# A change to a kernel

A Trainium2 kernel in raw Bass. Each change is traced through the code before it is run; then its result is given, and at the end why.

## The inputs

From the reference program:

~~~python
D_MODEL = 1024
BATCH = 1
SEQ = 512
DEPTH = 2
CHUNK = 64
N_MIXERS = 2
EPS = 1e-6
A_HEADS = 16
A_HEAD_DIM = 64
A_KV_HEADS = 2
A_GROUP = A_HEADS // A_KV_HEADS
A_WINDOW = 128
A_WINDOW_CHUNKS = A_WINDOW // CHUNK
ROPE_THETA = 500000.0
ROPE_DIM = A_HEAD_DIM // 4
A_Q_COLS = A_HEADS * A_HEAD_DIM
A_KV_COLS = A_KV_HEADS * A_HEAD_DIM
A_IN_COLS = A_Q_COLS + 2 * A_KV_COLS
R_HEADS = 4
R_QK_DIM = D_MODEL // R_HEADS
R_V_DIM = 2 * D_MODEL // R_HEADS
R_ROT_BASE = 10000.0
R_QK_COLS = R_HEADS * R_QK_DIM
R_V_COLS = R_HEADS * R_V_DIM
R_IN_COLS = 2 * R_QK_COLS + 2 * R_V_COLS
D_FF = 2816
CONV_WIDTH = 3
N_A_LAYERS = (DEPTH + 1) // 2
N_B_LAYERS = DEPTH // 2
kernel_name = "hybrid_swa_sink_retention_convffn"
_drawn_inputs = setup_inputs
def setup_inputs(seed: int = 0) -> dict:
    key = jax.random.key(seed)
    ks = jax.random.split(key, 14)
    f32 = jnp.float32
    def w(k, shape, fan_in):
        return jax.random.normal(k, shape, f32) * (fan_in ** -0.5)
    return {
        "x": jax.random.normal(ks[0], (BATCH, SEQ, D_MODEL), f32),
        "norm1_g": 1.0 + 0.02 * jax.random.normal(ks[1], (DEPTH, D_MODEL), f32),
        "norm2_g": 1.0 + 0.02 * jax.random.normal(ks[2], (DEPTH, D_MODEL), f32),
        "attn_w_qkv": w(ks[3], (N_A_LAYERS, D_MODEL, A_IN_COLS), D_MODEL),
        "attn_w_o": w(ks[4], (N_A_LAYERS, A_Q_COLS, D_MODEL), A_Q_COLS),
        "attn_q_gain": 1.0 + 0.02 * jax.random.normal(ks[5], (N_A_LAYERS, A_HEAD_DIM), f32),
        "attn_k_gain": 1.0 + 0.02 * jax.random.normal(ks[6], (N_A_LAYERS, A_HEAD_DIM), f32),
        "attn_sinks": 0.5 * jax.random.normal(ks[7], (N_A_LAYERS, A_HEADS), f32),
        "ret_w_in": w(ks[8], (N_B_LAYERS, D_MODEL, R_IN_COLS), D_MODEL),
        "ret_w_o": w(ks[9], (N_B_LAYERS, R_V_COLS, D_MODEL), R_V_COLS),
        "ffn_w_up": w(ks[10], (DEPTH, D_MODEL, 2 * D_FF), D_MODEL),
        "ffn_conv_w": w(ks[11], (DEPTH, CONV_WIDTH, 1, 2 * D_FF), CONV_WIDTH),
        "ffn_conv_b": 0.01 * jax.random.normal(ks[12], (DEPTH, 2 * D_FF), f32),
        "ffn_w_down": w(ks[13], (DEPTH, D_FF, D_MODEL), D_FF),
    }
def setup_inputs(seed=0):
    import zlib
    import numpy as np
    out = dict(_drawn_inputs(seed))
    spreads = {}
    factors = {'attn_q_gain': 8.0,
     'attn_k_gain': 8.0,
     'attn_sinks': 8.0,
     'ffn_conv_b': 4.667,
     'norm2_g': 2.923}
    for name, (base, spread) in spreads.items():
        noise = np.random.default_rng([zlib.crc32(name.encode()), seed]).standard_normal(out[name].shape)
        drawn = base * np.exp(spread * noise) if base else spread * noise
        out[name] = __import__('jax').numpy.asarray(drawn.astype(out[name].dtype))
    for name, factor in factors.items():
        out[name] = (out[name] * factor).astype(out[name].dtype)
    return out
~~~

## The kernel

This version passes the check below. Parts that the changes do not touch are left out, as marked.

~~~python
from contextlib import ExitStack
import numpy as np
import concourse.bass as bass
from concourse import mybir
F32 = mybir.dt.float32
F32R = mybir.dt.float32r
ALU = mybir.AluOpType
ACT = mybir.ActivationFunctionType
AX = mybir.AxisListType
P = 128
D = 1024
S = 512
KT = D // P
PT = S // P
EPS = 1e-6
CHUNK = 64
# ... lines 17 to 19 left out
A_SCALE = A_DH ** -0.5
# ... lines 21 to 26 left out
D_FF = 2816
FT = D_FF // P
UW = 2048
KVC = 256
KV_ACT = 2
WARM_COLS = 256
WARM_MMS = 4
HALF = S // 2
QUAD = UW // 4
T1, T4, T2, T3 = range(4)
# ... lines 37 to 44 stand in the diff
PAIR_Q = 1
PAIR_WO = 3
PAIR_UP = (5, 38)
PAIR_DN = (5 + FT // 2, 38 + FT // 2)
PAIR_RET = PAIR_DN[0] + DN_PAIRS
assert PAIR_RET == 22 and PAIR_RET + 4 * R_HEADS == PAIR_UP[1]
C_DMAS = 6
NORM_A, NORM_F0, NORM_R, NORM_F1 = range(4)
SQ_BASE = (0, KT, 2 * KT, 3 * KT + R_HEADS * RV_T)
SQ_HEAD = 3 * KT
XE_WH, XE_WO, XE_DN0 = 0, KT, 2 * KT
# ... lines 56 to 64 left out
XB = S // XT
CROSS_F0, CROSS_HEAD, CROSS_F1 = 0, 1, R_HEADS
ROW_F0, ROW_R, ROW_HEAD, ROW_F1 = 0, 1, 2, 1 + R_HEADS
def trunk(nc, x_first, xT, w_kv, w_q, w_ao, w_up0, w_dn0, w_ret, w_up1, w_dn1, conv, gain_col, gain_rot, sinks,
          ident_d, rot_a, rot_r, decay, root_mem, out):
    ctx = ExitStack()
    with ctx:
        def sb(name, shape, dt=F32, scope=ctx):
            return scope.enter_context(nc.sbuf_tensor(name, shape, dt))
        def sem(name):
            return ctx.enter_context(nc.semaphore(name))
# ... lines 76 to 81 stand in the diff
        w_hi = sb("w_hi", [P, 2, UW], F32R)
        w_lo = sb("w_lo", [P, 2, UW], F32R)
        ngain = sb("ngain", [P, GAINS])
        cvec = sb("cvec", [P, 2, FT, 8])
        ident = sb("ident", [P, P])
# ... lines 87 to 96 left out
        part = sb("part", [P, 4, XB])
        sel_r = sb("sel_r", [P, XT], F32R)
        part_r = sb("part_r", [P, 4, XB], F32R)
        ps = ctx.enter_context(nc.psum_tensor("ps", [P, 8, S], F32))
# ... lines 101 to 139 left out
        g_hi = sb("g_hi", [P, FT, S], F32R, scope=ffn)
        g_lo = sb("g_lo", [P, FT, S], F32R, scope=ffn)
# ... lines 142 to 177 left out
        tail_ok = sem("tail_ok")
# ... lines 179 to 184 left out
        w_loaded = [sem("w_loaded0"), sem("w_loaded1")]
        w_hi_ok, w_lo_ok, w_used = sem("w_hi_ok"), sem("w_lo_ok"), sem("w_used")
# ... lines 187 to 193 left out
        xe_ok = sem("xe_ok")
# ... lines 195 to 200 left out
        pool_step = sem("pool_step")
        kt_done, kt_ok, qt_done, qt_ok = (sem(n) for n in ("kt_done", "kt_ok", "qt_done", "qt_ok"))
        s_done, mx_ok, nm_ok, dm_ok, ex_ok, den_ok, rd_ok, pn_ok = (sem(n) for n in (
            "s_done", "mx_ok", "nm_ok", "dm_ok", "ex_ok", "den_ok", "rd_ok", "pn_ok"))
        nsink_ok = sem("nsink_ok")
        pz_ok = sem("pz_ok")
        pt_done, pt_ok, pv_done, ahi_ok, alo_ok = (sem(n) for n in (
            "pt_done", "pt_ok", "pv_done", "ahi_ok", "alo_ok"))
        u_ok, yb_ok, y1_ok, y_ok, ge_ok, gp_ok, ghi_ok, glo_ok = (sem(n) for n in (
            "u_ok", "yb_ok", "y1_ok", "y_ok", "ge_ok", "gp_ok", "ghi_ok", "glo_ok"))
        csr_ok, rt_ok, rot_ok, qhi_ok, qlo_ok, vhi_ok, vlo_ok = (sem(n) for n in (
            "csr_ok", "rt_ok", "rot_ok", "qhi_ok", "qlo_ok", "vhi_ok", "vlo_ok"))
        rs_done, pf_ok, phi_ok, plo_ok, gx_ok, sg_ok = (sem(n) for n in (
            "rs_done", "pf_ok", "phi_ok", "plo_ok", "gx_ok", "sg_ok"))
        o_done, on_ok, ot_ok, ohi_ok, olo_ok = (sem(n) for n in (
            "o_done", "on_ok", "ot_ok", "ohi_ok", "olo_ok"))
        ngain_ok, tf_ok, thi_ok, tlo_ok = (sem(n) for n in ("ngain_ok", "tf_ok", "thi_ok", "tlo_ok"))
        sum_ok, prod_done, mhi_ok, mlo_ok, ac_ok, cd_ok = (sem(n) for n in (
            "sum_ok", "prod_done", "mhi_ok", "mlo_ok", "ac_ok", "cd_ok"))
# ... lines 220 to 225 stand in the diff
            return PAIR_DN[layer] + n // 2, n % 2
        def down_group(layer, j):
            return DN_GROUPS * layer + j
        def down_form(f):
            if f == T2:
# ... lines 231 to 236 stand in the diff
            return td_sum[:, {T1: 0, T3: 1, T4: 2}[f], :, :]
        def value_forms(i):
            return ((0, wide(0)), (0, wide(1)), (1, wide(0)))[i]
        block = ctx.enter_context(nc.Block())
        def t_f32(f):
            return (sg[:, 0:2, :], sg[:, 2:4, :], sg[:, 0:2, :], pf[:, :, :])[f].rearrange("p a s -> p (a s)")
        def quad(q, q1=None):
            return slice(q * QUAD, (q + 1 if q1 is None else q1) * QUAD)
# ... lines 245 to 250 left out
        def q_sums(eng, n):
            if n % PT < PT - 1:
                eng.wait_ge(tile_done, TD_QKV + 3 * (n // PT + 1) + n % PT + 1)
            else:
                eng.wait_ge(w_used, 2 * (n // PT + 2))
# ... lines 256 to 264 left out
        KT_BANK, TT_BANK, PV_BANK = 2, 4, 5
# ... lines 266 to 268 left out
        def kv_load(eng, k):
            if k < KT:
                s, cols = kv_cols(k)
# ... lines 272 to 279 left out
        def _(sp):
            def load(src, pair, s, cols):
                sp.wait_ge(w_lo_ok, 2 * pair + s - 1)
                sp.dma_start(raw[:, s, 0:cols], src).then_inc(w_loaded[s], 16)
# ... lines 284 to 306 left out
            def spread(row, which, crossed=True):
                sp.wait_ge(row_ok, row + 1)
                if crossed:
                    sp.dma_start(root_mem.rearrange("t (c j) -> (t c) j", j=XT), root[:, 0:XT]).then_inc(row_out, 16)
                else:
                    sp.dma_start(root_mem, root[0:PT, :]).then_inc(row_out, 16)
                sp.wait_ge(row_out, 16 * row + 16)
                sp.dma_start(rbc[:, which, :],
                             root_mem.rearrange("t p -> (t p)").unsqueeze(0).to_broadcast([P, S])).then_inc(row_in, 16)
            def mlp(layer, w_up, w_dn):
                for j in range(2):
                    for s in range(2):
                        load(w_up[2 * j + s], PAIR_UP[layer] + j, s, UW)
                spread(ROW_F1 if layer else ROW_F0, 0)
                with sp.Fori(2, FT // 2) as j:
# ... lines 322 to 338 stand in the diff
            for s in range(2):
                load(w_ret[4 + s], PAIR_RET + 2, s, UW)
            for s in range(2):
                load_after_gates(w_ret[6 + s], PAIR_RET + 3, s, 0)
            with sp.Fori(0, R_HEADS - 1) as h:
                for i in range(4):
                    for s in range(2):
                        w_unit = rows(w_ret, 8 * h + 2 * (4 + i) + s)
# ... lines 347 to 355 left out
            for m in range(KT - 1):
                sp.wait_ge(xe_ok, XE_DN1 + m + 1)
                sp.dma_start(out[m], x[:, m, :]).then_inc(o_out, 16)
# ... lines 359 to 362 left out
        def _(act):
            for k in range(KV_ACT):
                kv_load(act, k)
            def split(pair, s, cols):
                act.wait_ge(w_loaded[s], 16 * (pair + 1))
                act.wait_ge(w_used, 2 * pair + s - 1)
                nc.scalar.activation(w_hi[:, s, 0:cols], raw[:, s, 0:cols], ACT.Copy).then_inc(w_hi_ok, 1)
            def hi_part(norm, m):
                nc.scalar.activation(h_hi[:, m, :], x[:, m, :], ACT.Copy,
                                     scale=gain[:, norm, m:m + 1]).then_inc(h_hi_ok, 1)
# ... lines 373 to 391 left out
            for k in range(KT):
                s, cols = kv_cols(k)
# ... lines 394 to 525 left out
            def mlp(layer, last_layer):
                up, dn = PAIR_UP[layer], PAIR_DN[layer]
                def up_pair(j, s, cols, first=False):
# ... lines 529 to 533 left out
                    for ab in range(2):
                        act.wait_ge(u_ok, 2 * f + ab + 1)
                        c = cvec[:, layer, bass.ds(i, 1), 4 * ab + 2:4 * ab + 4].rearrange("p o f -> p (o f)")
                        nc.scalar.activation(y[:, ab, :], u[:, ab, 2:S + 2], ACT.Identity,
                                             scale=c[:, 0:1], bias=c[:, 1:2]).then_inc(yb_ok, 1)
# ... lines 539 to 543 left out
                    nc.scalar.activation(g_hi[:, bass.ds(i, 1), :].rearrange("p o f -> p (o f)"), gp[:, :],
                                         ACT.Copy).then_inc(ghi_ok, 1)
                for s in range(2):
                    up_pair(0, s, UW, first=True)
                with act.Fori(1, FT // 2 - 1) as j:
                    for s in range(2):
                        up_pair(j, s, UW)
                for s in range(2):
                    up_pair(FT // 2 - 1, s, AW)
                def form_hi(f):
                    hi = down_form(f)[0]
# ... lines 555 to 590 stand in the diff
                    split(PAIR_RET, 1, UW)
            mlp(0, False)
            def split_summed(n, pair, s):
                act.wait_ge(sum_ok, 4 * n + 1)
                split(pair, s, UW)
            def mid_hi(n, s, i):
                act.wait_ge(prod_done, 6 * n + i + 1)
                act.wait_ge(sum_ok, 4 * n + i + 2)
                nc.scalar.activation(w_hi[:, s, quad(i)], raw[:, s, quad(i)], ACT.Copy).then_inc(mhi_ok, 1)
            def copy_c11(n, c, bank):
                act.wait_ge(prod_done, 6 * n + 2)
                nc.scalar.activation(c[:, 0, 0:HALF], ps[:, bank, HALF:S], ACT.Copy).then_inc(ac_ok, 1)
            def copy_lower(n, c, bank):
                act.wait_ge(prod_done, 6 * n + 4)
                nc.scalar.activation(c[:, 1, :], ps[:, bank + 1, :], ACT.Copy).then_inc(ac_ok, 1)
            def copy_c12(n, c, bank):
                act.wait_ge(prod_done, 6 * n + 5)
                nc.scalar.activation(c[:, 0, HALF:S], ps[:, bank, 0:HALF], ACT.Copy).then_inc(ac_ok, 1)
            def value_mid_hi(h, i):
                s, cols = value_forms(i)
# ... lines 611 to 617 left out
            def qkvg(h, first, final=False):
# ... lines 619 to 633 left out
                if first:
# ... lines 635 to 638 left out
                    for t in range(PT):
                        nc.scalar.activation(v_hi[:, t, :], ps[:, 4 + t, :], ACT.Copy,
                                             scale=rcol[:, 0, t:t + 1]).then_inc(vhi_ok, 1)
# ... lines 642 to 650 left out
                else:
# ... lines 652 to 661 left out
                    for a in range(2):
                        done = nc.scalar.activation(rt[:, 2 * a:2 * a + 2, HALF:S],
# ... lines 664 to 744 left out
        def _(dve):
            def split(pair, s, cols):
                dve.wait_ge(w_hi_ok, 2 * pair + s + 1)
                nc.vector.tensor_tensor(w_lo[:, s, 0:cols], raw[:, s, 0:cols], w_hi[:, s, 0:cols].bitcast(F32),
                                        ALU.subtract).then_inc(w_lo_ok, 1)
# ... lines 750 to 753 left out
            def lo_static(norm, m):
                lo_tile(norm, m, x[:, m, :], h_hi[:, m, :], h_lo[:, m, :], gain[:, norm, m:m + 1])
# ... lines 756 to 983 left out
            def mlp(layer, last_layer):
                up, dn = PAIR_UP[layer], PAIR_DN[layer]
                td = (TD_UP0, TD_UP1)[layer]
                def up_pair(j, s, cols, first=False):
# ... lines 988 to 1016 left out
                    nc.vector.tensor_tensor(g_lo[gi].rearrange("p o f -> p (o f)"), gp[:, :],
                                            g_hi[gi].rearrange("p o f -> p (o f)").bitcast(F32),
                                            ALU.subtract).then_inc(glo_ok, 1)
# ... lines 1020 to 1024 left out
                for s in range(2):
                    up_pair(FT // 2 - 1, s, AW)
                xe = (XE_DN0, XE_DN1)[layer]
                def form_lo(i, f):
                    hi, lo = down_form(f)
                    dve.wait_ge(fhi_ok, 4 * layer + i + 1)
                    if f == T2:
                        nc.vector.scalar_tensor_tensor(lo, down_sum(f), -1.0, hi.bitcast(F32), ALU.mult,
# ... lines 1033 to 1038 stand in the diff
                                            ALU.subtract).then_inc(dml_ok, 1)
                def add_part(dst, bank, cols, done):
                    nc.vector.tensor_tensor(dst, ps[:, bank, cols], dst, ALU.add).then_inc(done, 1)
# ... lines 1042 to 1048 stand in the diff
                    if j == 0:
                        for i, f in enumerate((T1, T4, T2, T3)):
                            form_lo(i, f)
# ... lines 1052 to 1102 stand in the diff
            def rotary(p, s, h, first=False):
                dve.wait_ge(w_used, 2 * p + s + 1)
                if first:
                    dve.wait_ge(csr_ok, 2)
                if s == 1:
# ... lines 1108 to 1113 left out
            def rotated_lo(h, s):
                for i in range(2):
                    n = 2 * s + i
                    dve.wait_ge(qhi_ok, 4 * h + n + 1)
                    nc.vector.tensor_tensor(qk_lo[:, n, :], rt[:, 2 * i, :], qk_hi[:, n, :].bitcast(F32),
                                            ALU.subtract).then_inc(qlo_ok, 1)
            def sum_first(n, pair, s):
                dve.wait_ge(w_loaded[s], 16 * (pair + 1))
# ... lines 1122 to 1136 left out
            def value_mid_lo(h, i):
                s, cols = value_forms(i)
# ... lines 1139 to 1166 left out
            def sub_lower(n, pair, s, c, bank):
                dve.wait_ge(w_used, 2 * pair + s + 1)
                low = c[:, 1, :].rearrange("p (a s) -> p a s", s=HALF)
                nc.vector.scalar_tensor_tensor(low, ps[:, bank, 0:HALF].unsqueeze(1).to_broadcast([P, 2, HALF]), -1.0,
                                               low, ALU.mult, ALU.subtract).then_inc(cd_ok, 1)
            def turned(f):
# ... lines 1173 to 1185 left out
                for k in range(KT // 2):
                    k1 = k + KT // 2
                    if f == 0:
                        last = nc.vector.scalar_tensor_tensor(dst[:, k, :], x[:, k, 0:HALF], gain[:, NORM_R, k:k + 1],
                                                              pf_half(k), ALU.mult, ALU.subtract)
                    elif f == 1:
                        last = nc.vector.scalar_tensor_tensor(dst[:, k, :], x[:, k1, HALF:S],
                                                              gain[:, NORM_R, k1:k1 + 1], pf_half(k), ALU.mult,
                                                              ALU.subtract)
                    elif f == 2:
                        last = nc.vector.scalar_tensor_tensor(dst[:, k, :], x[:, k, 0:HALF],
# ... lines 1197 to 1199 left out
                    else:
                        last = nc.vector.scalar_tensor_tensor(dst[:, k, :], x[:, k1, 0:HALF],
# ... lines 1202 to 1318 left out
                def gated(m):
                    dve.wait_ge(sq_ok, SQ_HEAD + 4 * h + m + 1)
                    dve.wait_ge(sg_ok, 4 * h + m + 1)
                    nc.vector.tensor_tensor(rt[:, m, :], ps[:, m, :], sg[:, m, :], ALU.mult).then_inc(on_ok, 1)
# ... lines 1323 to 1409 left out
        def _(pool):
            steps = [0]
            def step(ins):
                steps[0] += 1
                ins.then_inc(pool_step, 1)
                pool.wait_ge(pool_step, steps[0])
# ... lines 1416 to 1445 left out
            def token_sums(layer):
                def part(src, half, base):
                    return src[:, base:base + KB, half * HALF:(half + 1) * HALF].bitcast(F32)
                def ready(tiles):
                    pool.wait_ge(glo_ok, FT * layer + tiles)
                b11 = sq.rearrange("p a (b s) -> p (a b) s", s=HALF)
                b12 = down_sum(T2)
                t1, t3, t4 = (down_sum(f) for f in (T1, T3, T4))
                tt = nc.gpsimd.tensor_tensor
# ... lines 1455 to 1459 left out
                tt(t1, b11, b12, ALU.subtract).then_inc(fs_ok, 1)
                ready(2 * KB + 3)
                step(tt(t3, part(g_hi, 1, KB), b12, ALU.subtract))
                ready(2 * KB + 4)
                tt(t3, t3, part(g_lo, 1, KB), ALU.add).then_inc(fs_ok, 1)
                ready(2 * KB + 5)
                pool.wait_ge(fs_ok, 4 * layer + 2)
                tt(b12, b11, t3, ALU.add).then_inc(fs_ok, 1)
                ready(2 * KB + 6)
                pool.wait_ge(fs_ok, 4 * layer + 3)
# ... lines 1470 to 1475 stand in the diff
                    last = nc.gpsimd.tensor_tensor(rotg[:, i, cs, :, :], rota[:, cs, :, :],
                                                   grot[:, i, cs, :].unsqueeze(1).to_broadcast([P, PT, A_ROT]),
                                                   ALU.mult)
            step(last)
            pool.wait_ge(kvar_ok, 1)
# ... lines 1481 to 1595 left out
        def _(pe):
# ... lines 1597 to 1600 left out
            def weights(s, c0, c1):
                return w_hi[:, s, c0:c1], w_lo[:, s, c0:c1]
            def hidden(k, c0=0, c1=S):
                return h_hi[:, k, c0:c1], h_lo[:, k, c0:c1]
            def unit(pair, s):
                pe.wait_ge(w_lo_ok, 2 * pair + s + 1)
# ... lines 1607 to 1859 left out
            def product(dst, s, q, moving, start, first_k=0, last_k=KT // 2):
                for k in range(first_k, last_k):
                    c = q * QUAD + k * P
                    st, mv = weights(s, c, c + P), moving(k)
                    last = k == KT // 2 - 1
                    nc.tensor.matmul(dst, st[0], mv[0], start=start and k == 0, stop=False, skip_group_check=True)
                    nc.tensor.matmul(dst, st[0], mv[1], start=False, stop=False, skip_group_check=True)
                    done = nc.tensor.matmul(dst, st[1], mv[0], start=False, stop=last, skip_group_check=True)
                return done
            def mlp(layer):
                up, dn = PAIR_UP[layer], PAIR_DN[layer]
                norm = (NORM_F0, NORM_F1)[layer]
                def up_pair(j, s, first=False):
                    f = FT * layer + 2 * j + s
                    unit(up + j, s)
                    for ab in range(2):
# ... lines 1876 to 1892 left out
                        last.then_inc(w_used if ab else tile_done, 1)
                for s in range(2):
                    up_pair(0, s, first=True)
                with pe.Fori(1, FT // 2) as j:
                    for s in range(2):
                        up_pair(j, s)
                xe = (XE_DN0, XE_DN1)[layer]
                def formed(f):
                    hi, lo = down_form(f)
                    return lambda k: (hi[:, k, :], lo[:, k, :])
# ... lines 1903 to 1910 stand in the diff
                    for e in range(2):
                        pair, s = down_unit(layer, j, e)
                        unit(pair, s)
                        for k in range(KD):
                            t = 2 * KB + k
                            if j == 0 and e == 0 and (k == 0 or t >= FT - 4):
                                pe.wait_ge(glo_ok, FT * layer + (FT - 4 if k == 0 else t + 1))
                            st = weights(s, k * P, (k + 1) * P)
                            nc.tensor.matmul(ps[:, bank + e, :], st[0], g_hi[:, t, :], start=k == 0, stop=False,
                                             skip_group_check=True)
                            nc.tensor.matmul(ps[:, bank + e, :], st[0], g_lo[:, t, :], start=False, stop=False,
                                             skip_group_check=True)
                            last = nc.tensor.matmul(ps[:, bank + e, :], st[1], g_hi[:, t, :], start=False,
                                                    stop=k == KD - 1, skip_group_check=True)
                        last.then_inc(w_used, 1)
                    pair, s = down_unit(layer, j, 2)
                    unit(pair, s)
                    both = ps[:, bank + 2, 0:HALF]
                    product(both, s, 0, gated(0, 0), True).then_inc(dp_done, 1)
                    product(ps[:, bank, 0:HALF], s, 1, gated(0, KB), False).then_inc(dp_done, 1)
                    if j == 0:
                        pe.wait_ge(flo_ok, 4 * (layer + 1))
# ... lines 1933 to 1947 stand in the diff
            def turned(i):
                return lambda k: (tT_hi[:, i, k, :], tT_lo[:, i, k, :])
            def value_product(bank, c0, s, q, tokens, start):
                for j in range(2):
                    for k in range(KT // 2):
                        c = (q * KT // 2 + k) * HALF
                        st, mv = tokens(k), weights(s, c, c + HALF)
                        st = [part[:, j * P:(j + 1) * P] for part in st]
# ... lines 1956 to 1959 left out
                        done = nc.tensor.matmul(dst, st[1], mv[0], start=False, stop=last, skip_group_check=True)
                return done
            def left(bank):
                return ps[:, bank, 0:HALF]
            def right(bank):
                return ps[:, bank, HALF:S]
            def first_three(n, s, bank):
                product(left(bank), s, 0, pure(0, 0), True).then_inc(prod_done, 1)
# ... lines 1968 to 2100 left out
            def project(h, p):
                def part(s, e, first_k, last_k):
                    for k in range(first_k, last_k):
                        if s == 0 and e == 0:
                            pe.wait_ge(olo_ok, 4 * h + k + 1)
                        c = (e * RV_T + k) * P
                        done = mm3(ps[:, e, :], weights(s, c, c + P), (o_hi[:, k, :], o_lo[:, k, :]),
                                   k == 0, k == RV_T - 1)
                    return done
# ... lines 2110 to 2128 left out
        return (np.arange(S, dtype=np.float32)[:, None] * inv[None, :]).astype(np.float64)
# ... lines 2130 to 2139 left out
    return np.eye(P, dtype=np.float32), rot_a, rot_r, decay.astype(np.float32)
def kernel(x, norm1_g, norm2_g, attn_w_qkv, attn_w_o, attn_q_gain, attn_k_gain, attn_sinks,
# ... lines 2142 to 2156 left out
    def stationary(w, kt, per):
        n = w.shape[1] // P
        return w.reshape(kt, P, n // per, per, P).transpose(2, 1, 3, 0, 4).reshape(n // per, P, per * kt * P)
    wqkv = A(attn_w_qkv)[0]
    arrays["w_kv"] = c(moving(wqkv[:, D:], KVC).transpose(1, 0, 2).reshape(P, KT * KVC))
    arrays["w_q"] = c(np.concatenate([moving(wqkv[:, 0:S], S), moving(wqkv[:, S:D], S)]))
    wao = A(attn_w_o)[0].reshape(2, 4, P, 2, 4, P)
    arrays["w_ao"] = c(wao.transpose(0, 3, 2, 4, 1, 5).reshape(4, P, UW))
    for layer in range(2):
        wu = A(ffn_w_up)[layer].reshape(KT, P, 2, FT, P)
# ... lines 2167 to 2174 stand in the diff
    units = []
    for h in range(R_HEADS + 1):
        if h < R_HEADS:
            units += [stationary(wr[:, i * D + h * R_QK:i * D + (h + 1) * R_QK], KT, 2) for i in range(2)]
        if h > 0:
            units.append(stationary(wo[(h - 1) * R_V:h * R_V], RV_T, 4))
# ... lines 2181 to 2209 left out
~~~

## The check

Each version is built for the chip and then run in the instruction-level simulator with its race detector on. The run must end, and the outputs must be finite and agree with the reference within bounds. A version can fail by a data race, a semaphore race, a deadlock, NaN or inf, wrong values, a read of memory that it has not written, or a refusal by the build. The simulator fills memory that was never written with NaN and refuses most reads of bytes that still belong to an earlier tile.

## Change 1, to the kernel above

~~~diff
--- before.py
+++ after.py
@@ -37,8 +37,16 @@
 KB = KT // 2
 KD = FT - 2 * KB
 AW = KD * P
+KR = FT - 4 * KB
+RW = 2 * KR * P
 DN_GROUPS = KT // 2
 DN_PAIRS = 3 * DN_GROUPS // 2
+DOUBLE = ((False, True, True, False), (False, True, True, True))
+BLOCKS = [0]
+PRODUCTS = [0]
+for _double in DOUBLE[0] + DOUBLE[1]:
+    BLOCKS.append(BLOCKS[-1] + (2 if _double else 1))
+    PRODUCTS.append(PRODUCTS[-1] + (12 if _double else 6))
 GAINS = 4 * KT
 FRONT = 2 * GAINS
 PAIR_KV = 0
@@ -76,6 +84,10 @@
         gain_x = sb("gain_x", [P, FRONT + KT * S])
         gain = gain_x[:, FRONT - GAINS:FRONT].rearrange("p (n k) -> p n k", k=KT)
         x = gain_x[:, FRONT:FRONT + KT * S].rearrange("p (k s) -> p k s", s=S)
+        hs = ExitStack()
+        sb("hs_h", [P, KT, S], scope=hs)
+        h_sum = sb("h_sum", [P, KT, S], scope=hs)
+        hs.close()
         h_hi = sb("h_hi", [P, KT, S], F32R)
         h_lo = sb("h_lo", [P, KT, S], F32R)
         raw = sb("raw", [P, 2, UW])
@@ -220,6 +232,7 @@
         vs_ok, vp_done, vmh_ok, vml_ok, va_ok, vd_ok = (sem(n) for n in (
             "vs_ok", "vp_done", "vmh_ok", "vml_ok", "va_ok", "vd_ok"))
         fs_ok, fhi_ok, flo_ok = sem("fs_ok"), sem("fhi_ok"), sem("flo_ok")
+        ns_ok, nhi_ok, nlo_ok = sem("ns_ok"), sem("nhi_ok"), sem("nlo_ok")
         ds_ok, dp_done, dmh_ok, dml_ok, dx_ok = (sem(n) for n in ("ds_ok", "dp_done", "dmh_ok", "dml_ok", "dx_ok"))
         def down_unit(layer, j, i):
             n = 3 * j + i
@@ -231,6 +244,17 @@
                 return g_hi[:, 0:KB, HALF:S], g_lo[:, 0:KB, HALF:S]
             i = {T1: 0, T3: 1, T4: 2}[f]
             return td_hi[:, i, :, :], td_lo[:, i, :, :]
+        def down_cols(layer, j, i):
+            if DOUBLE[layer][j]:
+                return UW if i else RW
+            return UW if i == 2 else AW
+        def next_blocks(src, f):
+            i = {T1: 0, T3: 1, T4: 2, T2: 3}[f]
+            return src[:, 2 * i:2 * i + 2, :].rearrange("p k (a s) -> p (k a) s", s=HALF)
+        def next_form(f):
+            return next_blocks(h_hi, f), next_blocks(h_lo, f)
+        def next_sum(f):
+            return next_blocks(h_sum, f)
         def down_sum(f):
             if f == T2:
                 return g_sum[:, 0:KB, HALF:S]
@@ -322,17 +346,23 @@
                     for s in range(2):
                         load(rows(w_up, 2 * j + s), PAIR_UP[layer] + j, s, UW)
                 for j in range(DN_GROUPS):
+                    n = BLOCKS[down_group(layer, j)]
                     for i in range(3):
                         pair, s = down_unit(layer, j, i)
-                        if i == 1 and j > 0:
-                            sp.wait_ge(dml_ok, 3 * down_group(layer, j))
-                            sp.dma_start(raw[:, s, 0:AW], w_dn[3 * j + i][:, 0:AW]).then_inc(w_loaded[s], 16)
+                        cols = down_cols(layer, j, i)
+                        unit = w_dn[3 * j + i][:, 0:cols]
+                        if j > 0 and i == 1:
+                            load_after_blocks(unit, s, cols, n)
+                        elif j > 0 and i == 0 and DOUBLE[layer][j - 1]:
+                            load_after_blocks(unit, s, cols, n - 1)
                         else:
-                            load(w_dn[3 * j + i][:, 0:UW if i == 2 else AW], pair, s, UW if i == 2 else AW)
+                            load(unit, pair, s, cols)
+            def load_after_blocks(src, s, cols, n):
+                sp.wait_ge(dml_ok, 3 * n)
+                sp.dma_start(raw[:, s, 0:cols], src).then_inc(w_loaded[s], 16)
             mlp(0, w_up0, w_dn0)
             load(w_ret[0], PAIR_RET, 0, UW)
-            sp.wait_ge(dml_ok, 3 * DN_GROUPS)
-            sp.dma_start(raw[:, 1, :], w_ret[1]).then_inc(w_loaded[1], 16)
+            load_after_blocks(w_ret[1], 1, UW, BLOCKS[DN_GROUPS])
             for s in range(2):
                 load(w_ret[2 + s], PAIR_RET + 1, s, UW)
             spread(ROW_R, 0, crossed=False)
@@ -555,36 +585,63 @@
                     act.wait_ge(fs_ok, 4 * layer + {T1: 1, T3: 2, T4: 4, T2: 4}[f])
                     nc.scalar.activation(hi, down_sum(f), ACT.Copy,
                                          scale=-1.0 if f == T2 else 1.0).then_inc(fhi_ok, 1)
-                def down_mid_hi(n, s, i):
-                    act.wait_ge(dp_done, 6 * n + i + 1)
+                def next_hi(f):
+                    act.wait_ge(ns_ok, 4 * layer + {T1: 1, T3: 2, T2: 3, T4: 4}[f])
+                    nc.scalar.activation(next_form(f)[0], next_sum(f), ACT.Copy,
+                                         scale=-1.0 if f == T2 else 1.0).then_inc(nhi_ok, 1)
+                def down_mid_hi(n, s, i, products):
+                    act.wait_ge(dp_done, products)
                     act.wait_ge(ds_ok, 4 * n + i + 2)
                     nc.scalar.activation(w_hi[:, s, quad(i)], raw[:, s, quad(i)], ACT.Copy).then_inc(dmh_ok, 1)
                 def next_operand(m):
                     act.wait_ge(xe_ok, XE_DN0 + m + 1)
                     hi_part(NORM_R, m)
                     square(SQ_BASE[NORM_R], m, x[:, m, :])
+                def split_following(j):
+                    if j + 1 < DN_GROUPS:
+                        split(*down_unit(layer, j + 1, 0), down_cols(layer, j + 1, 0))
+                    elif not last_layer:
+                        split(PAIR_RET, 0, UW)
                 def down(j):
-                    n = down_group(layer, j)
+                    g = down_group(layer, j)
+                    n, done = BLOCKS[g], PRODUCTS[g]
                     if j == 0:
                         act.wait_ge(glo_ok, FT * (layer + 1))
                         for f in (T1, T4, T2, T3):
                             form_hi(f)
                     else:
-                        if not last_layer:
-                            next_operand(2 * j - 2)
-                            next_operand(2 * j - 1)
                         split(*down_unit(layer, j, 1), AW)
+                        act.wait_ge(xe_ok, XE_DN0 + 2 * j)
+                        for m in range(2 * j):
+                            next_operand(m)
                     act.wait_ge(ds_ok, 4 * n + 1)
                     pair, s = down_unit(layer, j, 2)
                     split(pair, s, UW)
-                    if j + 1 < DN_GROUPS:
-                        split(*down_unit(layer, j + 1, 0), AW)
-                    elif not last_layer:
-                        split(PAIR_RET, 0, UW)
+                    if j == 0:
+                        next_hi(T1)
+                        next_hi(T3)
+                    split_following(j)
                     for i in range(3):
-                        down_mid_hi(n, s, i)
+                        down_mid_hi(n, s, i, done + i + 1)
+                    if j == 0:
+                        next_hi(T2)
+                        next_hi(T4)
+                def down_double(j):
+                    g = down_group(layer, j)
+                    n, done = BLOCKS[g], PRODUCTS[g]
+                    (pair_a, a), (pair_b, b) = down_unit(layer, j, 1), down_unit(layer, j, 2)
+                    act.wait_ge(ds_ok, 4 * n + 1)
+                    split(pair_a, a, UW)
+                    act.wait_ge(ds_ok, 4 * (n + 1) + 1)
+                    split(pair_b, b, UW)
+                    for i in range(3):
+                        down_mid_hi(n, a, i, done + i + 1)
+                    down_mid_hi(n + 1, b, 0, done + 5)
+                    split_following(j)
+                    down_mid_hi(n + 1, b, 1, done + 9)
+                    down_mid_hi(n + 1, b, 2, done + 9)
                 for j in range(DN_GROUPS):
-                    down(j)
+                    (down_double if DOUBLE[layer][j] else down)(j)
                 if not last_layer:
                     next_operand(KT - 2)
                     next_operand(KT - 1)
@@ -1033,6 +1090,32 @@
                                                        ALU.subtract).then_inc(flo_ok, 1)
                     else:
                         nc.vector.tensor_tensor(lo, down_sum(f), hi.bitcast(F32), ALU.subtract).then_inc(flo_ok, 1)
+                def next_lo(i, f):
+                    hi, lo = next_form(f)
+                    dve.wait_ge(nhi_ok, 4 * layer + i + 1)
+                    if f == T2:
+                        nc.vector.scalar_tensor_tensor(lo, next_sum(f), -1.0, hi.bitcast(F32), ALU.mult,
+                                                       ALU.subtract).then_inc(nlo_ok, 1)
+                    else:
+                        nc.vector.tensor_tensor(lo, next_sum(f), hi.bitcast(F32), ALU.subtract).then_inc(nlo_ok, 1)
+                def block_first(n, pair, s):
+                    dve.wait_ge(w_loaded[s], 16 * (pair + 1))
+                    nc.vector.tensor_tensor(raw[:, s, quad(2)], raw[:, s, quad(2)], raw[:, s, quad(3)],
+                                            ALU.add).then_inc(ds_ok, 1)
+                def block_others(n, pair, s):
+                    dve.wait_ge(w_lo_ok, 2 * pair + s + 1)
+                    nc.vector.tensor_tensor(raw[:, s, quad(0)], raw[:, s, quad(0)], raw[:, s, quad(2)],
+                                            ALU.add).then_inc(ds_ok, 1)
+                    dve.wait_ge(ds_ok, 4 * n + 2)
+                    nc.vector.tensor_tensor(raw[:, s, quad(1)], raw[:, s, quad(1)], raw[:, s, quad(0)],
+                                            ALU.add).then_inc(ds_ok, 1)
+                    nc.vector.tensor_tensor(raw[:, s, quad(2)], raw[:, s, quad(0)], raw[:, s, quad(3)],
+                                            ALU.subtract).then_inc(ds_ok, 1)
+                def split_following(j):
+                    if j + 1 < DN_GROUPS:
+                        split(*down_unit(layer, j + 1, 0), down_cols(layer, j + 1, 0))
+                    elif not last_layer:
+                        split(PAIR_RET, 0, UW)
                 def down_mid_lo(n, s, i):
                     dve.wait_ge(dmh_ok, 3 * n + i + 1)
                     nc.vector.tensor_tensor(w_lo[:, s, quad(i)], raw[:, s, quad(i)], w_hi[:, s, quad(i)].bitcast(F32),
@@ -1042,7 +1125,8 @@
                 def sub_part(dst, bank, cols, done):
                     nc.vector.tensor_tensor(dst, dst, ps[:, bank, cols], ALU.subtract).then_inc(done, 1)
                 def down(j):
-                    n = down_group(layer, j)
+                    g = down_group(layer, j)
+                    n, done = BLOCKS[g], PRODUCTS[g]
                     bank = 0 if j % 2 else 4
                     x1, x2 = x[:, 2 * j, :], x[:, 2 * j + 1, :]
                     left, right = slice(0, HALF), slice(HALF, S)
@@ -1052,51 +1136,87 @@
                     else:
                         split(*down_unit(layer, j, 1), AW)
                     pair, s = down_unit(layer, j, 2)
-                    dve.wait_ge(w_loaded[s], 16 * (pair + 1))
-                    nc.vector.tensor_tensor(raw[:, s, quad(2)], raw[:, s, quad(2)], raw[:, s, quad(3)],
-                                            ALU.add).then_inc(ds_ok, 1)
+                    block_first(n, pair, s)
                     split(pair, s, UW)
-                    dve.wait_ge(w_lo_ok, 2 * pair + s + 1)
-                    nc.vector.tensor_tensor(raw[:, s, quad(0)], raw[:, s, quad(0)], raw[:, s, quad(2)],
-                                            ALU.add).then_inc(ds_ok, 1)
-                    dve.wait_ge(ds_ok, 4 * n + 2)
-                    nc.vector.tensor_tensor(raw[:, s, quad(1)], raw[:, s, quad(1)], raw[:, s, quad(0)],
-                                            ALU.add).then_inc(ds_ok, 1)
-                    nc.vector.tensor_tensor(raw[:, s, quad(2)], raw[:, s, quad(0)], raw[:, s, quad(3)],
-                                            ALU.subtract).then_inc(ds_ok, 1)
-                    dve.wait_ge(dp_done, 6 * n + 1)
+                    block_others(n, pair, s)
+                    if j == 0:
+                        next_lo(0, T1)
+                        next_lo(1, T3)
+                    dve.wait_ge(dp_done, done + 1)
                     add_part(x1[:, left], bank + 2, left, dx_ok)
-                    if j + 1 < DN_GROUPS:
-                        split(*down_unit(layer, j + 1, 0), AW)
-                    elif not last_layer:
-                        split(PAIR_RET, 0, UW)
+                    split_following(j)
                     for i in range(3):
                         down_mid_lo(n, s, i)
-                    dve.wait_ge(dp_done, 6 * n + 3)
+                    dve.wait_ge(dp_done, done + 3)
                     add_part(x1[:, right], bank + 3, left, dx_ok)
                     sub_part(x2[:, right], bank + 3, left, dx_ok)
-                    dve.wait_ge(dp_done, 6 * n + 5)
-                    dve.wait_ge(dx_ok, 5 * n + 2)
+                    dve.wait_ge(dp_done, done + 5)
+                    dve.wait_ge(dx_ok, 5 * g + 2)
                     add_part(x1[:, right], bank + 2, left, dx_ok)
-                    dve.wait_ge(dp_done, 6 * n + 4)
-                    dve.wait_ge(dx_ok, 5 * n + 3)
+                    dve.wait_ge(dp_done, done + 4)
+                    dve.wait_ge(dx_ok, 5 * g + 3)
                     add_part(x2, bank + 1, slice(0, S), dx_ok)
-                    dve.wait_ge(dp_done, 6 * n + 6)
-                    dve.wait_ge(dx_ok, 5 * n + 4)
+                    dve.wait_ge(dp_done, done + 6)
+                    dve.wait_ge(dx_ok, 5 * g + 4)
                     add_part(x1, bank, slice(0, S), xe_ok)
                     dve.wait_ge(w_used, 2 * pair + s + 1)
-                    dve.wait_ge(dx_ok, 5 * n + 5)
+                    dve.wait_ge(dx_ok, 5 * g + 5)
                     if last_layer and j == DN_GROUPS - 1:
                         sub_part(x2[:, left], bank + 2, left, xe_ok)
                         sub_part(x2[:, right], bank + 2, left, tail_ok)
                     else:
                         nc.vector.tensor_tensor(x2[:, left], x2[:, left], ps[:, bank + 2, left], ALU.subtract)
                         sub_part(x2[:, right], bank + 2, left, xe_ok)
-                    if not last_layer:
-                        lo_static(NORM_R, 2 * j)
-                        lo_static(NORM_R, 2 * j + 1)
+                    if not last_layer and j == DN_GROUPS - 1:
+                        for m in range(KT):
+                            lo_static(NORM_R, m)
+                def down_double(j):
+                    g = down_group(layer, j)
+                    n, done = BLOCKS[g], PRODUCTS[g]
+                    (pair_a, a), (pair_b, b) = down_unit(layer, j, 1), down_unit(layer, j, 2)
+                    bank = 0 if j % 2 else 4
+                    x1, x2 = x[:, 2 * j, :], x[:, 2 * j + 1, :]
+                    left, right = slice(0, HALF), slice(HALF, S)
+                    block_first(n, pair_a, a)
+                    split(pair_a, a, UW)
+                    if j == 1:
+                        next_lo(2, T2)
+                        next_lo(3, T4)
+                    block_others(n, pair_a, a)
+                    block_first(n + 1, pair_b, b)
+                    split(pair_b, b, UW)
+                    block_others(n + 1, pair_b, b)
+                    down_mid_lo(n, a, 0)
+                    dve.wait_ge(dp_done, done + 5)
+                    add_part(x1[:, left], bank + 2, left, dx_ok)
+                    down_mid_lo(n, a, 1)
+                    down_mid_lo(n, a, 2)
+                    dve.wait_ge(dp_done, done + 6)
+                    add_part(x1[:, right], bank + 3, left, dx_ok)
+                    sub_part(x2[:, right], bank + 3, left, dx_ok)
+                    for i in range(3):
+                        down_mid_lo(n + 1, b, i)
+                    split_following(j)
+                    dve.wait_ge(dp_done, done + 10)
+                    dve.wait_ge(dx_ok, 5 * g + 3)
+                    add_part(x2, bank + 1, slice(0, S), dx_ok)
+                    dve.wait_ge(dp_done, done + 11)
+                    dve.wait_ge(dx_ok, 5 * g + 4)
+                    nc.vector.tensor_tensor(x1[:, right], ps[:, bank + 2, left], x1[:, right], ALU.add)
+                    nc.vector.tensor_tensor(x2[:, left], x2[:, left], ps[:, bank + 2, left], ALU.subtract)
+                    sub_part(x2[:, right], bank + 2, left, dx_ok)
+                    dve.wait_ge(dp_done, done + 12)
+                    dve.wait_ge(dx_ok, 5 * g + 5)
+                    add_part(x1, bank, slice(0, S), xe_ok)
+                    dve.wait_ge(w_used, 2 * pair_b + b + 1)
+                    if last_layer and j == DN_GROUPS - 1:
+                        sub_part(x2[:, left], bank + 3, right, xe_ok)
+                        sub_part(x2[:, right], bank + 3, right, tail_ok)
+                    else:
+                        nc.vector.tensor_tensor(x2[:, left], x2[:, left], ps[:, bank + 3, right], ALU.subtract)
+                        sub_part(x2[:, right], bank + 3, right, xe_ok)
                 for j in range(DN_GROUPS):
-                    down(j)
+                    (down_double if DOUBLE[layer][j] else down)(j)
                 if not last_layer:
                     split(PAIR_RET, 1, UW)
             mlp(0, False)
@@ -1470,6 +1590,22 @@
                 step(tt(t4, part(g_hi, 0, KB), b12, ALU.subtract))
                 ready(2 * KB + 7)
                 tt(t4, t4, part(g_lo, 0, KB), ALU.add).then_inc(fs_ok, 1)
+                base = 2 * KB
+                b12 = next_sum(T2)
+                t1, t3, t4 = (next_sum(f) for f in (T1, T3, T4))
+                ready(base + 2 * KB)
+                pool.wait_ge(fs_ok, 4 * layer + 4)
+                step(tt(b11, part(g_hi, 0, base), part(g_lo, 0, base), ALU.add))
+                pool.wait_ge(w_used, 2 * PAIR_DN[layer])
+                step(tt(b12, part(g_hi, 1, base), part(g_lo, 1, base), ALU.add))
+                tt(t1, b11, b12, ALU.subtract).then_inc(ns_ok, 1)
+                step(tt(t3, part(g_hi, 1, base + KB), b12, ALU.subtract))
+                tt(t3, t3, part(g_lo, 1, base + KB), ALU.add).then_inc(ns_ok, 1)
+                pool.wait_ge(ns_ok, 4 * layer + 2)
+                tt(b12, b11, t3, ALU.add).then_inc(ns_ok, 1)
+                pool.wait_ge(ns_ok, 4 * layer + 3)
+                step(tt(t4, part(g_hi, 0, base + KB), b12, ALU.subtract))
+                tt(t4, t4, part(g_lo, 0, base + KB), ALU.add).then_inc(ns_ok, 1)
             pool.wait_ge(c_in, 16 * C_DMAS)
             for i in range(2):
                 for cs in range(2):
@@ -1903,8 +2039,61 @@
                 def gated(half, base):
                     cols = slice(half * HALF, (half + 1) * HALF)
                     return lambda k: (g_hi[:, base + k, cols], g_lo[:, base + k, cols])
+                def next_formed(f):
+                    hi, lo = next_form(f)
+                    return lambda k: (hi[:, k, :], lo[:, k, :])
+                def down_double(j):
+                    g = down_group(layer, j)
+                    n = BLOCKS[g]
+                    bank = 0 if j % 2 else 4
+                    if j >= 2:
+                        pe.wait_ge(xe_ok, xe + 2 * (j - 1))
+                    (pair_a, a), (pair_b, b) = down_unit(layer, j, 1), down_unit(layer, j, 2)
+                    pair, s = down_unit(layer, j, 0)
+                    unit(pair, s)
+                    for e in range(2):
+                        for k in range(KR):
+                            t = 4 * KB + k
+                            st = weights(s, (e * KR + k) * P, (e * KR + k + 1) * P)
+                            nc.tensor.matmul(ps[:, bank + e, :], st[0], g_hi[:, t, :], start=k == 0, stop=False,
+                                             skip_group_check=True)
+                            nc.tensor.matmul(ps[:, bank + e, :], st[0], g_lo[:, t, :], start=False, stop=False,
+                                             skip_group_check=True)
+                            last = nc.tensor.matmul(ps[:, bank + e, :], st[1], g_hi[:, t, :], start=False,
+                                                    stop=k == KR - 1, skip_group_check=True)
+                    last.then_inc(w_used, 1)
+                    c11, c12 = ps[:, bank, 0:HALF], ps[:, bank, HALF:S]
+                    c21, both = ps[:, bank + 1, 0:HALF], ps[:, bank + 2, 0:HALF]
+                    two, low = ps[:, bank + 3, 0:HALF], ps[:, bank + 3, HALF:S]
+                    unit(pair_a, a)
+                    product(both, a, 0, gated(0, 0), True).then_inc(dp_done, 1)
+                    product(c11, a, 1, gated(0, KB), False).then_inc(dp_done, 1)
+                    product(two, a, 2, formed(T1), True).then_inc(dp_done, 1)
+                    product(c21, a, 3, formed(T4), False).then_inc(dp_done, 1)
+                    unit(pair_b, b)
+                    product(both, b, 0, gated(0, 2 * KB), False).then_inc(dp_done, 1)
+                    if j == 1:
+                        pe.wait_ge(nlo_ok, 4 * (layer + 1))
+                    product(two, b, 2, next_formed(T1), False).then_inc(dp_done, 1)
+                    pe.wait_ge(dml_ok, 3 * n + 1)
+                    pe.wait_ge(dx_ok, 5 * g + 1)
+                    product(both, a, 0, formed(T2), False).then_inc(dp_done, 1)
+                    pe.wait_ge(dml_ok, 3 * n + 2)
+                    product(c12, a, 1, gated(1, KB), False).then_inc(dp_done, 1)
+                    pe.wait_ge(dml_ok, 3 * n + 3)
+                    pe.wait_ge(dx_ok, 5 * g + 3)
+                    product(low, a, 2, formed(T3), True).then_inc(w_used, 1)
+                    product(c11, b, 1, gated(0, 3 * KB), False).then_inc(dp_done, 1)
+                    product(c21, b, 3, next_formed(T4), False).then_inc(dp_done, 1)
+                    pe.wait_ge(dml_ok, 3 * (n + 1) + 1)
+                    product(both, b, 0, next_formed(T2), False).then_inc(dp_done, 1)
+                    pe.wait_ge(dml_ok, 3 * (n + 1) + 2)
+                    product(c12, b, 1, gated(1, 3 * KB), False).then_inc(dp_done, 1)
+                    pe.wait_ge(dml_ok, 3 * (n + 1) + 3)
+                    product(low, b, 2, next_formed(T3), False).then_inc(w_used, 1)
                 def down(j):
-                    n = down_group(layer, j)
+                    g = down_group(layer, j)
+                    n = BLOCKS[g]
                     bank = 0 if j % 2 else 4
                     if j >= 2:
                         pe.wait_ge(xe_ok, xe + 2 * (j - 1))
@@ -1933,15 +2122,15 @@
                     product(ps[:, bank + 3, 0:HALF], s, 2, formed(T1), True).then_inc(dp_done, 1)
                     product(ps[:, bank + 1, 0:HALF], s, 3, formed(T4), False).then_inc(dp_done, 1)
                     pe.wait_ge(dml_ok, 3 * n + 1)
-                    pe.wait_ge(dx_ok, 5 * n + 1)
+                    pe.wait_ge(dx_ok, 5 * g + 1)
                     product(both, s, 0, formed(T2), False).then_inc(dp_done, 1)
                     pe.wait_ge(dml_ok, 3 * n + 2)
                     product(ps[:, bank, HALF:S], s, 1, gated(1, KB), False).then_inc(dp_done, 1)
                     pe.wait_ge(dml_ok, 3 * n + 3)
-                    pe.wait_ge(dx_ok, 5 * n + 4)
+                    pe.wait_ge(dx_ok, 5 * g + 4)
                     product(both, s, 2, formed(T3), False).then_inc(w_used, 1)
                 for j in range(DN_GROUPS):
-                    down(j)
+                    (down_double if DOUBLE[layer][j] else down)(j)
             mlp(0)
             def pure(half, base):
                 return lambda k: hidden(base + k, half * HALF, (half + 1) * HALF)
@@ -2167,8 +2356,15 @@
         wu_arr = c(wu.transpose(3, 1, 2, 0, 4).reshape(FT, P, UW))
         wd = A(ffn_w_down)[layer].reshape(FT, P, DN_GROUPS, 2, P)
         wd_arr = np.zeros((DN_GROUPS, 3, P, UW), np.float32)
-        wd_arr[:, 0:2, :, 0:AW] = wd[2 * KB:].transpose(2, 3, 1, 0, 4).reshape(DN_GROUPS, 2, P, AW)
-        wd_arr[:, 2] = wd[:2 * KB].transpose(2, 1, 3, 0, 4).reshape(DN_GROUPS, P, UW)
+        for j in range(DN_GROUPS):
+            two = wd[:, :, j]
+            if DOUBLE[layer][j]:
+                wd_arr[j, 0, :, 0:RW] = two[4 * KB:].transpose(1, 2, 0, 3).reshape(P, RW)
+                wd_arr[j, 1] = two[:2 * KB].transpose(1, 2, 0, 3).reshape(P, UW)
+                wd_arr[j, 2] = two[2 * KB:4 * KB].transpose(1, 2, 0, 3).reshape(P, UW)
+            else:
+                wd_arr[j, 0:2, :, 0:AW] = two[2 * KB:].transpose(2, 1, 0, 3).reshape(2, P, AW)
+                wd_arr[j, 2] = two[:2 * KB].transpose(1, 2, 0, 3).reshape(P, UW)
         wd_arr = wd_arr.reshape(3 * DN_GROUPS, P, UW)
         arrays[f"w_up{layer}"], arrays[f"w_dn{layer}"] = wu_arr, wd_arr
     wr, wo = A(ret_w_in)[0], A(ret_w_o)[0]
~~~

### Trace

1. Hunks in order.
 - Constants: `KR`, `RW`, `DOUBLE`, `BLOCKS`, `PRODUCTS`.
 - Allocation: scope `hs` with `hs_h` and `h_sum`, closed before `h_hi` and `h_lo`.
 - Semaphores `ns_ok`, `nhi_ok`, `nlo_ok`; helpers `down_cols`, `next_blocks`, `next_form`, `next_sum`.
 - SP: down loads wait on `dml_ok` through `load_after_blocks`.
 - ACT: `next_hi`, `split_following`, `down_double`; `next_operand` moved to a later group.
 - DVE: `next_lo`, `block_first`, `block_others`, `down_double`; `lo_static` moved to the last group.
 - Pool: a second set of token sums in `h_sum`.
 - PE: `down_double` on four banks, `down` with group and block indices.
 - Host: `wd_arr` layout per group.

2. Constants. KB=4, FT=22, KR=6, RW=1536, AW=1792. `BLOCKS` = 0,1,3,5,6,7,9,11,13 and `PRODUCTS` = 0,6,18,30,36,42,54,66,78. PE `down` raises `dp_done` 6 times. `down_double` raises it for a0, a1, a2, a3, b0, b2, a0', a1', b1, b3, b0', b1', which is 12. `w_used` rises 3 times per group in both forms. `ds_ok` is 4 and `dml_ok` 3 per block. `dx_ok` is 5 per group in both forms. The counts close.

3. Raw slots. In group 1 the units are 3 (slot 1), 4 (slot 0) and 5 (slot 1). Unit 4 waits `dml_ok` 3, the end of block 0, which held slot 0. Unit 6 (slot 0) waits 3*(3-1)=6, the end of block 1, which is unit 4. Unit 7 waits 9, the end of unit 5's block. Unit 9 waits 12 and unit 10 waits 15, matching blocks 3 and 4. `w_ret[1]` waits 18 = 3*6. The remaining loads replace slots split only once, so `w_lo_ok` covers them. Closed.

4. ACT and DVE in `down_double(1)`: can they block each other? ACT splits b after `ds_ok` 4*(n+1)+1, which DVE reaches after `w_hi_ok` of a. ACT's `split_following` waits for a's last product; PE needs `dml_ok` 3n+3 and `dx_ok` 5g+3 first. DVE issues both before `down_mid_lo(n + 1, b, i)`. The load for that split waits only for a's block to end. `down_mid_hi(n + 1, b, 1, done + 9)` then follows PE's b1. No cycle appears.

5. Banks in `down_double`. `two` starts bank+3, and `low` starts it again over `HALF:S`. The Trainium skill, on PSUM, says that a first matmul clears the written-bits of the whole bank in the quadrants written, not the data. `two` is complete by then (a2 and b2), and `pe.wait_ge(dx_ok, 5 * g + 3)` means DVE has read it. `both` is rewritten after `dx_ok` 5g+1. At done+10, +11 and +12 DVE reads bank+1, bank+2 and bank while PE writes other banks. No collision appears.

6. Overwriting `h_hi`. Before writing b12, Pool waits `pool.wait_ge(w_used, 2 * PAIR_DN[layer])`, so PE has finished the up products that read `h_hi` and `h_lo`. ACT's `next_hi` follows through `ns_ok`. The next norm's `hi_part` waits `xe_ok` XE_DN0+6, after group 2's last product, so PE has finished `next_formed`. DVE's `lo_static` now comes in group 3, after the same point. Closed.

7. Addresses of `h_sum`. `hs_h` and `h_sum` are each [P, 8, 512] of 4 bytes. `hs.close()` frees them, and `h_hi` and `h_lo` of equal size take the space in the same order. So `h_sum` lies on `h_lo`, and `next_sum(f)` on the bytes of `next_form(f)[1]`. Thus each `next_lo` writes over its own sum in place. Question: has every other reader of that sum finished?

8. T1: t1 is written and raises `ns_ok` to 1; only ACT and DVE read it, and DVE waits `nhi_ok` 1. Closed.

9. T2: Pool reads b12 for `step(tt(t4, part(g_hi, 0, base + KB), b12, ALU.subtract))` after `ns_ok` 3. DVE's `next_lo(2, T2)` comes in group 1 after `split(pair_a, a, UW)`, which waits on ACT's split of a. ACT issues that after `next_hi(T4)`, which waited `ns_ok` 4. So Pool's read has finished. Closed.

10. T3 in layer 0. Pool: `tt(t3, t3, part(g_lo, 1, base + KB), ALU.add).then_inc(ns_ok, 1)` makes `ns_ok` 2. Then come `pool.wait_ge(ns_ok, 4 * layer + 2)` and `tt(b12, b11, t3, ALU.add).then_inc(ns_ok, 1)`, which reads t3 and only on completion makes `ns_ok` 3.
 ACT: `next_hi(T3)` waits `T3: 2`, reads t3 and makes `nhi_ok` 2.
 DVE: `next_lo(1, T3)` waits `nhi_ok` 2 and writes `lo` over block pair 1 of `h_lo`, the bytes of t3.
 The chain to DVE carries `ns_ok` 2 only.

11. Does another wait bring `ns_ok` 3 to DVE? In `down(0)` DVE has by then waited on `fhi_ok`, `w_loaded`, `w_hi_ok`, `w_lo_ok`, `ds_ok` and `nhi_ok`. ACT's waits for 3 and 4 stand at the end of its `down(0)`, after the mids, so they do not precede `nhi_ok` 2. PE does not wait on the sums before this point; its `nlo_ok` wait is in group 1. Nothing orders Pool's read of t3 before DVE's write. The first set of sums escapes this because there ACT forms T3 after T4 and T2, which wait for `fs_ok` 4.

12. Can the two overlap in time? Both Pool's add and ACT's copy are released by `ns_ok` 2, over 1024 elements per partition. The Trainium skill, on GPSIMD, puts a two-input add at about 2.6 cycles per element, over 2 µs here. For ScalarE it gives 0.833 ns per element plus about 186 ns, near 1 µs. DVE's wait can thus be met while Pool still reads t3. If the values are damaged, b12 takes low parts in place of sums; but the unordered pair exists on any schedule.

13. Remaining places. b11 in `sq` is rewritten after `fs_ok` 4, past the earlier b11 reads, and later ACT squares come after ACT's `ns_ok` 4 wait. The new Pool operands are fp32 in SBUF. The host layout matches the PE indices: `(e * KR + k) * P` against [e, k], and quadrants by (row half, e). These close.

14. Weighing. Counts, slots, banks and the waits between engines hold. The single fault is in step 10: DVE overwrites t3 through `h_lo` while Pool's `tt(b12, b11, t3, ALU.add)` may still read it, with no semaphore between. It is met in layer 0, group 0, before any output. The forecast is a data race in SBUF.

Verdict before the run: it fails with a data race (chance of passing: 6 in 100).

### Result

The version failed with a data race.

~~~text
RaceCondition: Single-core race (core 0)
WRITE(h_lo) without proper synchronization with prior op READ(h_sum) which is Pool instruction #109, but this WRITE is only synchronized with Pool instructions through #108.
Prior Instruction I-4095 :  PL TensorTensor wait:S[ns_ok]>=2 out=[dt.float32@h_sum_set+3072:[[4096, 128], [1, 1024]]] in=[dt.float32@sq_set:[[1024, 128], [1, 1024]], dt.float32@h_sum_set+1024:[[4096, 128], [1, 1024]]] op=AluOpType.add  update:S[ns_ok]++1
Current Instruction I-2499 : DVE TensorTensor wait:S[nhi_ok]>=2 out=[dt.float32r@h_lo_set+1024:[[4096, 128], [1, 1024]]] in=[dt.float32@h_sum_set+1024:[[4096, 128], [1, 1024]], dt.float32@h_hi_set+1024:[[4096, 128], [1, 1024]]] op=AluOpType.subtract  update:S[nlo_ok]++1
~~~

## Trying a fix

Step 10 found this. `ns_ok`>=2 in the message is Pool's add reading t3 at `h_sum` offset 1024; `nhi_ok`>=2 is DVE's `next_lo(1, T3)` writing `h_lo` there. `T3: 3` makes ACT, hence `nhi_ok` 2, carry that add's completion, in both layers.

~~~diff
--- before.py
+++ after.py
@@ -587,5 +587,5 @@
                                          scale=-1.0 if f == T2 else 1.0).then_inc(fhi_ok, 1)
                 def next_hi(f):
-                    act.wait_ge(ns_ok, 4 * layer + {T1: 1, T3: 2, T2: 3, T4: 4}[f])
+                    act.wait_ge(ns_ok, 4 * layer + {T1: 1, T3: 3, T2: 3, T4: 4}[f])
                     nc.scalar.activation(next_form(f)[0], next_sum(f), ACT.Copy,
                                          scale=-1.0 if f == T2 else 1.0).then_inc(nhi_ok, 1)
~~~

Pool raises `ns_ok` 3 only when its add has read t3, so DVE's write now follows through ACT. Pool needs nothing from ACT between 2 and 3, so no cycle arises, and no count changes. T2 and T4 stay guarded by ACT's wait for 4 before unit a's split. The remaining risk is a second fault in the double groups' waits or in left-out lines; the recounted slots, banks and counts hold. Chance of passing: 85 in 100.

The patched version passed the check.

The run confirms that `T3: 3` is enough for this check; the patched version was not run on a chip. The patch cures the fault: `nhi_ok` 2 now follows Pool's last read of t3. It gives up the overlap of ACT's copy of t3 with Pool's add. A DVE wait for `ns_ok` `4 * layer + 3` before `next_lo(1, T3)` would by the code keep it, but was not tried.

## Why change 1 failed

The rule comes from the message and from the Trainium skill's overview: engines meet only through semaphores, and unsynchronised access to the same memory is a real hazard. A count raised when a sum is ready does not show that its producer's later read is over. Before the change there was no `h_sum` on the bytes of `h_lo`, so no such read existed. On hardware Pool's add could read low parts as sums; this was not run on a chip.

The trace in hindsight. The forecast was right. Steps 7, 10 and 11 decided it and hold: shared bytes, the `ns_ok` 2 chain, and no other wait carrying 3.

Step 13's "quadrants by (row half, e)" is false as an order: `transpose(1, 2, 0, 3)` puts e outside, so quadrant = 2e + row half, as PE uses it. Its conclusion stands.

Step 11's remark that the first sums escape by ACT's order rests partly on left-out allocations of `td_sum` and `td_lo`. Step 9 holds as traced; the patched version leaves T2 as it was and passes. The failing run settles the overlap of `h_sum` and `h_lo` at t3.

To carry over. When a change lets a write land on bytes that still hold an earlier value, as a scratch sum overwritten by its own low part, check that the order before the write covers the last read of the earlier value by every engine. That includes a later read by the engine that produced it; a count that shows only that the value is ready is not enough.
